# A change to a kernel

A Trainium2 kernel in Tile. Each change is traced through the code before it is run; then its result is given, and at the end why.

## The inputs

From the reference program:

~~~python
D_MODEL = 2048
BATCH = 1
SEQ = 512
DEPTH = 1
GRID_W = 64
N_MIXERS = 2
N_NA_LAYERS = (DEPTH + N_MIXERS - 1) // N_MIXERS
N_MLA_LAYERS = DEPTH // N_MIXERS
RMS_EPS = 1e-6
NA_HEADS = 16
NA_HEAD_DIM = 128
NA_WIDTH = NA_HEADS * NA_HEAD_DIM
NA_KH_MAX = 8
NA_KW = 16
MLA_HEADS = 16
Q_LORA_RANK = 512
KV_LORA_RANK = 512
QK_NOPE_DIM = 128
QK_ROPE_DIM = 64
QK_HEAD_DIM = QK_NOPE_DIM + QK_ROPE_DIM
V_HEAD_DIM = 128
MLA_WIDTH = MLA_HEADS * V_HEAD_DIM
MLA_IN_DIM = Q_LORA_RANK + KV_LORA_RANK + QK_ROPE_DIM + MLA_WIDTH
ROPE_THETA = 10000.0
Q_BLOCK = 128
kernel_name = "hybrid_na_mla_sandwich_encoder"
_drawn_inputs = setup_inputs
def setup_inputs(seed: int = 0) -> dict:
    key = jax.random.key(seed)
    ks = jax.random.split(key, 13)
    def w(k, shape, fan_in):
        return jax.random.normal(k, shape, jnp.float32) * fan_in ** -0.5
    def gain(k, shape):
        return 1.0 + 0.05 * jax.random.normal(k, shape, jnp.float32)
    return {
        "x": jax.random.normal(ks[0], (BATCH, SEQ, D_MODEL), jnp.float32),
        "norm_pre": gain(ks[1], (DEPTH, D_MODEL)),
        "norm_post": gain(ks[2], (DEPTH, D_MODEL)),
        "na_w_in": w(ks[3], (N_NA_LAYERS, D_MODEL, 4 * NA_WIDTH), D_MODEL),
        "na_rpb": 0.1 * jax.random.normal(ks[4], (N_NA_LAYERS, NA_HEADS, 2 * NA_KH_MAX - 1, 2 * NA_KW - 1), jnp.float32),
        "na_w_out": w(ks[5], (N_NA_LAYERS, NA_WIDTH, D_MODEL), NA_WIDTH),
        "mla_w_in": w(ks[6], (N_MLA_LAYERS, D_MODEL, MLA_IN_DIM), D_MODEL),
        "mla_q_norm": gain(ks[7], (N_MLA_LAYERS, Q_LORA_RANK)),
        "mla_w_q_b": w(ks[8], (N_MLA_LAYERS, Q_LORA_RANK, MLA_HEADS * QK_HEAD_DIM), Q_LORA_RANK),
        "mla_kv_norm": gain(ks[9], (N_MLA_LAYERS, KV_LORA_RANK)),
        "mla_w_kv_b": w(ks[10], (N_MLA_LAYERS, KV_LORA_RANK, MLA_HEADS * (QK_NOPE_DIM + V_HEAD_DIM)), KV_LORA_RANK),
        "mla_w_out": w(ks[11], (N_MLA_LAYERS, MLA_WIDTH, D_MODEL), MLA_WIDTH),
    }
def setup_inputs(seed=0):
    import zlib
    import numpy as np
    out = dict(_drawn_inputs(seed))
    spreads = {}
    factors = {}
    for name, (base, spread) in spreads.items():
        noise = np.random.default_rng([zlib.crc32(name.encode()), seed]).standard_normal(out[name].shape)
        drawn = base * np.exp(spread * noise) if base else spread * noise
        out[name] = jnp.asarray(drawn.astype(out[name].dtype))
    for name, factor in factors.items():
        out[name] = (out[name] * factor).astype(out[name].dtype)
    return out
~~~

## The kernel

This version passes the check below. Lines that stand in the diff are not repeated here, as marked.

~~~python
from contextlib import ExitStack
import numpy as np
import concourse.bass as bass
import concourse.tile as tile
from concourse import mybir
from concourse._compat import with_exitstack
from concourse.masks import make_identity
F32 = mybir.dt.float32
F32R = mybir.dt.float32r
AF = mybir.ActivationFunctionType
ALU = mybir.AluOpType
P = 128
D = 2048
L = 512
GRID_W = 64
ROWS = L // GRID_W
HEADS = 16
HD = 128
KW = 16
KT = D // P
# ... lines 21 to 189 stand in the diff
                scalar=-3.0e38,
# ... lines 191 to 217 stand in the diff
            (2, 1, 0, o[:, P : 3 * P]),
            (1, 0, 1, o[:, 0 : 2 * P]),
# ... lines 220 to 226 stand in the diff
                if j == 0:
# ... lines 228 to 393 stand in the diff
            lo = min(max(col - KW // 2, 0), GRID_W - KW)
# ... lines 395 to 402 stand in the diff
    x2 = np.asarray(x).reshape(L, D)
# ... lines 404 to 415 stand in the diff
        "x": x2,
# ... lines 417 to 423 stand in the diff
    feeds = {k: np.ascontiguousarray(v) for k, v in feeds.items()}
    nc = bacc.Bacc("TRN2", target_bir_lowering=False, num_devices=1)
    aps = {k: nc.dram_tensor(f"in_{k}", v.shape, mybir.dt.from_np(v.dtype), kind="ExternalInput").ap() for k, v in feeds.items()}
    out = nc.dram_tensor("out", (L, D), F32, kind="ExternalOutput").ap()
    with tile.TileContext(nc) as tc:
        na_block(tc, *(aps[k] for k in ("xT", "x", "gpre", "gpost", "w_in", "w_out", "rpb", "mask")), out)
    r = run_bass_kernel_spmd(nc, [{f"in_{k}": v for k, v in feeds.items()}], core_ids=[0])
    return r.results[0]["out"].reshape(1, L, D)
~~~

## The check

Each version is built for the chip and then run in the instruction-level simulator with its race detector on. The run must end, and the outputs must be finite and agree with the reference within bounds. A version can fail by a data race, a semaphore race, a deadlock, NaN or inf, wrong values, a read of memory that it has not written, or a refusal by the build. The simulator fills memory that was never written with NaN and refuses most reads of bytes that still belong to an earlier tile. Tile gives a tile its slot at its first write; tiles of one tag take their slots in the order in which the code first writes them, while other ready work may be reordered; a deadlock over slots is found when the kernel is built.

## Change 1, to the kernel above

~~~diff
--- before.py
+++ after.py
@@ -21,169 +21,328 @@
 EPS = 1e-6
 SCALE = HD ** -0.5
 NEG = -1.0e30
-CK = 2
 TBL = 48
-NBIG = 26
 WARM = 8
 SHIFT = P // 2
-STEPS = (
-    (("q", 0), ("k", 0), ("z", 0), ("q", 1)),
-    None,
-    (("k", 1), ("z", 1), ("q", 2), ("k", 2)),
-    (("z", 2), ("q", 3), ("k", 3), ("z", 3)),
-)
+NSTEP = HEADS // 2
+NPASS = 7
+KH = KT // 2
+SLOTS = NPASS * KH
+A11, S1, A12, N2, A22, N4, N3 = range(NPASS)
+B11, B12, B21, B22 = range(4)
+NRAW = 4
+AHEAD = 2
 @with_exitstack
 def na_block(ctx: ExitStack, tc: tile.TileContext, xT, x, gpre, gpost, w_in, w_out, rpb, mask, out):
     nc = tc.nc
     PSUM = bass.MemoryType.PSUM
     cp = ctx.enter_context(tc.tile_pool(name="cp", bufs=1))
     wp = ctx.enter_context(tc.tile_pool(name="wp", bufs=3))
-    hp = ctx.enter_context(tc.tile_pool(name="hp", bufs=KT))
-    ap = ctx.enter_context(tc.tile_pool(name="ap", bufs=2))
-    sp = ctx.enter_context(tc.tile_pool(name="sp", bufs=2))
+    ag = ctx.enter_context(tc.tile_pool(name="ag", bufs=1))
+    ap = ctx.enter_context(tc.tile_pool(name="ap", bufs=4))
+    sp = ctx.enter_context(tc.tile_pool(name="sp", bufs=1))
     pm = ctx.enter_context(tc.tile_pool(name="pm", bufs=1, space=PSUM))
-    px = ctx.enter_context(tc.tile_pool(name="px", bufs=1, space=PSUM))
-    def big(name, dt=F32):
-        return ap.tile([P, L], dt, tag="big", name=name, bufs=NBIG)
+    px = ctx.enter_context(tc.tile_pool(name="px", bufs=2, space=PSUM))
+    dp = ctx.enter_context(tc.tile_pool(name="dp", bufs=1, space=bass.MemoryType.DRAM))
+    def small(tag, name, dt=F32):
+        return ap.tile([P, L], dt, tag=tag, name=name)
+    def pair(name):
+        return ap.tile([P, 2, L], F32, tag="c", name=name, bufs=6)
+    halves = {}
+    def pair_half(i):
+        if i % 2 == 0:
+            halves[i] = pair(f"yg{i}")
+        return halves[i - i % 2][:, i % 2, :]
     gcol = cp.tile([P, KT], F32, name="gcol")
     nc.scalar.dma_start(gcol, gpre)
     nc.scalar.preload_act_table_set("exp_and_others")
-    ones = cp.tile([P, P], F32, name="ones")
-    nc.vector.memset(ones, 1.0)
+    ident = cp.tile([P, P], F32, name="ident")
+    make_identity(nc, ident)
     warm = px.tile([P, P], F32, tag="T", name="warm")
     for i in range(WARM):
-        nc.tensor.matmul(warm, ones, ones, start=True, stop=True)
-    def load_bias(h):
-        raw = sp.tile([P, 7 * TBL + 32], F32, tag="braw", name=f"braw{h}", bufs=1)
-        src = bass.AP(rpb.tensor, rpb.offset + h * 15 * TBL, [[1, 16], [TBL, 8], [1, 7 * TBL + 32]])
-        nc.sync.dma_start(raw, src)
-        bm = sp.tile([P, 3, 256], F32, tag="bm", name=f"bm{h}")
-        rev = bass.AP(raw.tensor, raw.offset + 7 * TBL + 31, [raw.ap[0], [-1, 32], [-TBL, 8]])
-        for i in range(3):
-            nc.vector.tensor_tensor(
-                bm[:, i, :].rearrange("p (a b) -> p a b", b=8),
-                rev,
-                mask_sb[:, i, :].rearrange("p (a b) -> p a b", b=8),
-                ALU.add,
-            )
-        return bm
-    def load_w(src, n, name):
-        raw = wp.tile([P, CK, L], F32, tag="raw", name=f"raw_{name}")
-        nc.sync.dma_start(raw[:, :n, :], src)
-        return raw
-    def split_w(raw, n, name):
-        hi = wp.tile([P, CK, L], F32R, tag="hi", name=f"hi_{name}")
-        lo = wp.tile([P, CK, L], F32R, tag="lo", name=f"lo_{name}")
-        nc.scalar.copy(hi[:, :n, :], raw[:, :n, :])
-        nc.vector.tensor_tensor(lo[:, :n, :], raw[:, :n, :], hi[:, :n, :].bitcast(F32), ALU.subtract)
-        return hi, lo
-    def split(src, name, alloc=None):
-        alloc = alloc or (lambda nm: big(nm, F32R))
-        hi, lo = alloc(f"{name}h"), alloc(f"{name}l")
+        nc.tensor.matmul(warm, ident, ident, start=True, stop=True)
+    mhalf = cp.tile([P, 4], F32, name="mhalf")
+    nc.gpsimd.memset(mhalf, -0.5)
+    mask_sb = cp.tile([P, 3, 32], F32, name="mask_sb")
+    edge = {}
+    for i, zero in ((0, slice(0, 64)), (3, slice(192, 256))):
+        edge[i] = cp.tile([P, 256], F32, name=f"edge{i}")
+        nc.gpsimd.memset(edge[i][:, zero], 0.0)
+    rc = cp.tile([P, 4], F32, name="rc")
+    part = cp.tile([P, 4, 4], F32, name="part")
+    ms = cp.tile([P, 4], F32, name="ms")
+    A = {(k, o): ag.tile([P, 2, 256], F32R, tag=f"a{k}_{o}", name=f"a{k}_{o}") for k in range(KH) for o in range(NPASS)}
+    T = [cp.tile([P, L], F32, name=f"t{k}") for k in range(KH)]
+    def load_t(step, q, k):
+        nc.sync.dma_start(T[k], w_in[step, q, k])
+    def add_t(step, q, k):
+        nc.gpsimd.dma_start(T[k], w_in[step, q, k], accum_op=ALU.add)
+    X = {}
+    def load_x(k, half):
+        kk, late = k % KH, k >= KH
+        if k not in X:
+            if late:
+                X[k] = small("v" if kk < 4 else "z", f"x{k}")
+            elif kk < 4:
+                X[k] = small("qk", f"x{k}")
+            else:
+                if kk % 2 == 0:
+                    X["c", kk] = pair(f"x{k}")
+                X[k] = X["c", kk - kk % 2][:, kk % 2, :]
+        hs = slice(256 * half, 256 * half + 256)
+        nc.sync.dma_start(X[k][:, hs], xT[k][:, hs])
+    def scale_x(k, half):
+        t = X[k][:, 256 * half : 256 * half + 256]
+        nc.scalar.activation(t, t, AF.Copy, scale=gcol[:, k : k + 1])
+        return t
+    def split_a(src, k, o):
+        hi, lo = A[k, o][:, 0, :], A[k, o][:, 1, :]
         nc.scalar.copy(hi, src)
         nc.vector.tensor_tensor(lo, src, hi.bitcast(F32), ALU.subtract)
+    def prep_a(o, k):
+        x0, x1 = (X.get(k), X.get(k + KH))
+        h0, h1 = slice(0, 256), slice(256, 512)
+        if o == A11:
+            split_a(scale_x(k, 0), k, o)
+        elif o == S1:
+            a, b = scale_x(k, 1), scale_x(k + KH, 1)
+            s = sp.tile([P, 256], F32, tag=f"p{1 + k % 2}", name=f"s1_{k}")
+            nc.vector.tensor_tensor(s, a, b, ALU.subtract)
+            split_a(s, k, o)
+        elif o == A12:
+            split_a(scale_x(k + KH, 0), k, o)
+            nc.vector.tensor_tensor(x0[:, h1], x0[:, h0], x0[:, h1], ALU.subtract)
+        elif o == N2:
+            nc.vector.tensor_tensor(x0[:, h0], x1[:, h1], x0[:, h1], ALU.add)
+            split_a(x0[:, h0], k, o)
+        elif o == A22:
+            split_a(x1[:, h1], k, o)
+        elif o == N4:
+            nc.vector.tensor_tensor(x0[:, h0], x1[:, h0], x0[:, h0], ALU.subtract)
+            split_a(x0[:, h0], k, o)
+        else:
+            split_a(x0[:, h1], k, o)
+    x_v = x.rearrange("(r c) d -> c r d", c=GRID_W)
+    out_v = out.rearrange("(r c) d -> c r d", c=GRID_W)
+    def square_x(i):
+        j, n = divmod(i, 4)
+        ns = slice(n * L, (n + 1) * L)
+        t = sp.tile([P, L], F32, tag=("bm", "braw")[i % 2], name=f"sq{i}")
+        if j == 0:
+            nc.sync.dma_start(t[0:64, :], x_v[56:64, :, ns])
+            nc.sync.dma_start(t[64:128, :], x_v[0:8, :, ns])
+        else:
+            nc.sync.dma_start(t, x_v[16 * j - 8 : 16 * j + 8, :, ns])
+        return lambda: nc.scalar.activation(t, t, AF.Square, accum_out=part[:, j, n : n + 1])
+    def rstd():
+        nc.vector.reduce_sum(ms, part, axis=mybir.AxisListType.X)
+        nc.vector.tensor_scalar(ms, ms, 1.0 / D, EPS, ALU.mult, ALU.add)
+        nc.gpsimd.tensor_tensor(rc, ms, mhalf, ALU.pow)
+    NIN = NSTEP * SLOTS
+    NOUT = 4 * KT
+    N = NIN + NOUT
+    def where(m):
+        return m // SLOTS, m % SLOTS // KH, m % KH
+    def is_raw(m):
+        return m >= NIN or where(m)[1] in (2, 5)
+    raws, at_prep = {}, {}
+    seq = [m for m in range(N) if is_raw(m)]
+    for i, m in enumerate(seq):
+        e = max(m - 6, seq[i - NRAW] if i >= NRAW else 0)
+        at_prep.setdefault(e, []).append(m)
+    def load_raw(m):
+        raws[m] = wp.tile([P, L], F32, tag="raw", name=f"raw{m}", bufs=NRAW)
+        if m < NIN:
+            step, p, k = where(m)
+            src = w_in[step, B21 if p == 2 else B22, k]
+        else:
+            n, k = divmod(m - NIN, KT)
+            src = w_out[n, k]
+        nc.sync.dma_start(raws[m], src)
+    W = {}
+    def prep(m):
+        if m < NIN:
+            step, p, k = where(m)
+            if step == 0:
+                prep_a(p, k)
+        src = raws.pop(m) if is_raw(m) else T[k]
+        hi = wp.tile([P, L], F32R, tag="hi", name=f"hi{m}")
+        lo = wp.tile([P, L], F32R, tag="lo", name=f"lo{m}")
+        nc.scalar.copy(hi, src)
+        nc.vector.tensor_tensor(lo, src, hi.bitcast(F32), ALU.subtract)
+        W[m] = (hi, lo)
+        if m < NIN:
+            if p == 0:
+                add_t(step, B12, k)
+            elif p == 1:
+                add_t(step, B22, k)
+            elif p == 3:
+                add_t(step, B21, k)
+            elif p == 4:
+                load_t(step, B12, k)
+                add_t(step, B22, k)
+            elif p == 6 and step + 1 < NSTEP:
+                load_t(step + 1, B11, k)
+        for r in at_prep.get(m, ()):
+            load_raw(r)
+    U, C = {}, {}
+    def chain(p):
+        return "XYXYZYZ"[p]
+    def mm_in(m):
+        step, p, k = where(m)
+        c = chain(p)
+        if p in (0, 1, 4) and k == 0:
+            b = (step + (c == "Y")) % 2
+            U[c] = [pm.tile([P, L], F32, tag=f"u{2 * b + s}", name=f"u{step}{c}{s}") for s in range(2)]
+        hi, lo = W.pop(m)
+        a = A[k, p]
+        ops = [(a[:, i, s * P : (s + 1) * P], w, s) for i, w in ((0, hi), (1, hi), (0, lo)) for s in range(2)]
+        if k == KH - 1:
+            ops.sort(key=lambda op: op[2])
+        seen = set()
+        for n, (l, r, s) in enumerate(ops):
+            nc.tensor.matmul(
+                U[c][s],
+                l,
+                r,
+                start=p in (0, 1, 4) and k == 0 and s not in seen,
+                stop=k == KH - 1 and n in (2, 5),
+                skip_group_check=True,
+            )
+            seen.add(s)
+        if k == KH - 1:
+            combine(step, p)
+    def combine(step, p):
+        u = U[chain(p)]
+        c = C.setdefault(step, {})
+        if p == 0:
+            c["12"] = pair(f"s1_{step}")
+            for s in range(2):
+                nc.scalar.copy(c["12"][:, s, :], u[s])
+        elif p == 1:
+            c["21"] = pair(f"s5_{step}")
+            for s in range(2):
+                nc.scalar.copy(c["21"][:, s, :], u[s])
+        elif p == 2:
+            c["11"] = pair(f"c11_{step}")
+            for s in range(2):
+                if step:
+                    nc.scalar.activation(c["11"][:, s, :], u[s], AF.Copy, scale=rc[:, s : s + 1])
+                else:
+                    nc.scalar.copy(c["11"][:, s, :], u[s])
+        elif p == 3:
+            c["22"] = pair(f"e_{step}")
+            for s in range(2):
+                nc.vector.tensor_tensor(c["22"][:, s, :], u[s], c["12"][:, s, :], ALU.subtract)
+            nc.vector.tensor_tensor(c["21"], c["22"], c["21"], ALU.subtract)
+        elif p == 4:
+            for s in range(2):
+                nc.vector.tensor_tensor(c["22"][:, s, :], u[s], c["22"][:, s, :], ALU.add)
+        elif p == 5:
+            for s in range(2):
+                nc.vector.tensor_tensor(c["12"][:, s, :], u[s], c["12"][:, s, :], ALU.subtract)
+            for s in range(2):
+                if step == 0:
+                    scale_c(c["11"], s, 0)
+                scale_c(c["12"], s, 0)
+        else:
+            for s in range(2):
+                nc.vector.tensor_tensor(c["21"][:, s, :], u[s], c["21"][:, s, :], ALU.subtract)
+                nc.vector.tensor_tensor(c["22"][:, s, :], c["22"][:, s, :], u[s], ALU.subtract)
+            for s in range(2):
+                scale_c(c["21"], s, 2)
+            for s in range(2):
+                scale_c(c["22"], s, 2)
+    def scale_c(t, s, j):
+        nc.scalar.activation(t[:, s, :], t[:, s, :], AF.Copy, scale=rc[:, j + s : j + s + 1])
+    T_of, q_of, k_of, z_of, v_of, bm_of, s_of, p_of, pt_of, col_of, g_of = ({} for _ in range(11))
+    graw = dp.tile([HEADS, P, L], F32, name="graw")
+    def split_v(pr, half):
+        src = C[pr][("12", "22")[half]][:, :, 0:256]
+        hi = ap.tile([P, 2, 256], F32R, tag="v", name=f"vh{pr}_{half}")
+        lo = ap.tile([P, 2, 256], F32R, tag="v", name=f"vl{pr}_{half}")
+        nc.scalar.copy(hi, src)
+        nc.vector.tensor_tensor(lo, src, hi.bitcast(F32), ALU.subtract)
+        v_of[pr, half] = (hi, lo)
+    def turn(h, kind):
+        pr, b = divmod(h, 2)
+        cols, at = (("12", "22"), 256 + b * P) if kind == "z" else (("11", "21"), 2 * b * P + (kind == "k") * P)
+        t = px.tile([P, L], F32, tag="T", name=f"t{kind}{h}")
+        for j in range(4):
+            src = C[pr][cols[j // 2]][:, j % 2, at : at + P]
+            if j:
+                dst = t[:, j * P - SHIFT : (j + 1) * P - SHIFT]
+            else:
+                dst = bass.AP(t.tensor, t.offset + L - SHIFT, [t.ap[0], [SHIFT - L, 2], [1, SHIFT]])
+            nc.tensor.transpose(dst, src, ident)
+        T_of[h, kind] = t
+    def split_q(h):
+        t = T_of.pop((h, "q"))
+        hi, lo = small("qk", f"q{h}h", F32R), small("qk", f"q{h}l", F32R)
+        nc.scalar.activation(hi, t, AF.Copy, scale=SCALE)
+        nc.vector.scalar_tensor_tensor(lo, t, SCALE, hi.bitcast(F32), ALU.mult, ALU.subtract)
+        q_of[h] = (hi, lo)
+    def split(t, name):
+        hi, lo = small("qk", f"{name}h", F32R), small("qk", f"{name}l", F32R)
+        nc.scalar.copy(hi, t)
+        nc.vector.tensor_tensor(lo, t, hi.bitcast(F32), ALU.subtract)
         return hi, lo
-    def mm3(o, a, b, start, stop):
-        ah, al = a
-        bh, bl = b
-        nc.tensor.matmul(o, ah, bh, start=start, stop=False)
-        nc.tensor.matmul(o, ah, bl, start=False, stop=False)
-        nc.tensor.matmul(o, al, bh, start=False, stop=stop)
-    xr, hT = {}, {}
-    def load_x(k, eng):
-        xr[k] = big(f"xr{k}")
-        eng.dma_start(xr[k], xT[k])
-    def take_x(k):
-        hi = hp.tile([P, L], F32R, tag="hi", name=f"hth{k}")
-        lo = hp.tile([P, L], F32R, tag="lo", name=f"htl{k}")
-        nc.scalar.activation(hi, xr[k], AF.Copy, scale=gcol[:, k : k + 1])
-        nc.vector.scalar_tensor_tensor(
-            lo, xr[k], gcol[:, k : k + 1], hi.bitcast(F32), ALU.mult, ALU.subtract
+    def split_k(h):
+        k_of[h] = split(T_of.pop((h, "k")), f"k{h}")
+    def gate0(h):
+        t = T_of[h, "z"]
+        a, m = small("z", f"za{h}"), small("z", f"zm{h}")
+        nc.scalar.activation(a, t, AF.Abs)
+        nc.scalar.activation(m, t, AF.Relu, scale=-1.0)
+        z_of[h] = (a, m)
+    def gate1(h):
+        a, m = z_of[h]
+        nc.scalar.activation(a, a, AF.Tanh, scale=0.5)
+        nc.scalar.activation(m, m, AF.Exp, scale=-1.0)
+    def gate2(h):
+        a, m = z_of[h]
+        nc.vector.scalar_tensor_tensor(a, a, 1.0, m, ALU.add, ALU.mult)
+        nc.vector.tensor_tensor(m, T_of.pop((h, "z")), a, ALU.mult)
+        z_of[h] = m
+    def load_bias(h):
+        raw = sp.tile([P, L], F32, tag="braw", name=f"braw{h}")
+        src = bass.AP(rpb.tensor, rpb.offset + h * 15 * TBL, [[1, 16], [TBL, 8], [1, 7 * TBL + 32]])
+        nc.sync.dma_start(raw[:, 0 : 7 * TBL + 32], src)
+        bm_of[h] = (raw, sp.tile([P, 3, 256], F32, tag="bm", name=f"bm{h}"))
+    def bias(h, i):
+        raw, bm = bm_of[h]
+        rev = bass.AP(raw.tensor, raw.offset + 7 * TBL + 31, [raw.ap[0], [-1, 32], [-TBL, 8]])
+        nc.vector.tensor_tensor(
+            bm[:, i, :].rearrange("p (a b) -> p a b", b=8),
+            rev,
+            mask_sb[:, i, :].unsqueeze(2).to_broadcast([P, 32, 8]),
+            ALU.add,
         )
-        hT[k] = (hi, lo)
-    def square_x(k):
-        nc.scalar.activation(xr[k], xr[k], AF.Square)
-        if k:
-            nc.gpsimd.tensor_tensor(xr[0], xr[0], xr[k], ALU.add)
-    rstd_b = cp.tile([P, L], F32, name="rstd_b")
-    rc = cp.tile([P, 4], F32, name="rc")
-    def rstd_columns():
-        acc = xr[0]
-        pc = px.tile([P, 4], F32, tag="T", name="pc")
-        for t in range(4):
-            nc.tensor.matmul(pc[:, t : t + 1], acc[:, t * P : (t + 1) * P], ones[:, 0:1], start=True, stop=True)
-        ms = cp.tile([P, 4], F32, name="ms")
-        nc.vector.tensor_scalar(ms, pc, 1.0 / D, EPS, ALU.mult, ALU.add)
-        nc.gpsimd.tensor_tensor(rc, ms, mhalf, ALU.pow)
-    def rstd_rows():
-        dg = big("dg")
-        for t in range(4):
-            nc.vector.tensor_scalar(dg[:, t * P : (t + 1) * P], ident, rc[:, t : t + 1], None, ALU.mult)
-        pb = px.tile([P, L], F32, tag="O", name="pb")
-        nc.tensor.matmul(pb, ones, dg, start=True, stop=True)
-        nc.scalar.copy(rstd_b, pb)
-    q_of, k_of, z_of, bm_of, s_of, p_of, pt_of, g_of = ({} for _ in range(8))
-    v_of = {}
-    def evac(kind, ps, h):
-        t = big(f"{kind}{h}")
-        for dst, src in ((slice(0, L - SHIFT), slice(SHIFT, L)), (slice(L - SHIFT, L), slice(0, SHIFT))):
-            if kind == "q":
-                nc.vector.scalar_tensor_tensor(t[:, dst], ps[:, src], SCALE, rstd_b[:, src], ALU.mult, ALU.mult)
-            else:
-                nc.vector.tensor_tensor(t[:, dst], ps[:, src], rstd_b[:, src], ALU.mult)
-        if kind == "q":
-            q_of[h] = split(t, f"q{h}")
-        elif kind == "k":
-            k_of[h] = split(t, f"k{h}")
-        else:
-            z_of[h] = t
-    def evac_v(ps, j, grp):
-        hi, lo = big(f"v{grp}_{j}h", F32R), big(f"v{grp}_{j}l", F32R)
-        s = rc[:, j : j + 1]
-        nc.scalar.activation(hi, ps, AF.Copy, scale=s)
-        nc.vector.scalar_tensor_tensor(lo, ps, s, hi.bitcast(F32), ALU.mult, ALU.subtract)
-        v_of[grp, j] = (hi, lo)
-    def gate(h):
-        z = z_of[h]
-        e = big(f"e{h}")
-        nc.scalar.activation(e, z, AF.Exp, scale=-1.0)
-        nc.vector.tensor_scalar(e, e, 1.0, None, ALU.add)
-        nc.vector.reciprocal(e, e)
-        nc.vector.tensor_tensor(z, z, e, ALU.mult)
     WIN = {0: (0, 64), 1: (64, 256), 2: (192, 0), 3: (256, 192)}
     VALID = {0: (64, 256), 1: (0, 256), 2: (0, 256), 3: (0, 192)}
-    def scores(h):
+    def scores(h, a):
         qh, ql = q_of[h]
         kh, kl = k_of[h]
-        for a, order in ((0, (0, 1)), (1, (3, 2))):
-            s = px.tile([P, L], F32, tag="S", name=f"s{h}_{a}", bufs=2)
-            for i in order:
-                tok, col = WIN[i]
-                mm3(
-                    s[:, col : col + 256],
-                    (qh[:, i * P : (i + 1) * P], ql[:, i * P : (i + 1) * P]),
-                    (kh[:, tok : tok + 256], kl[:, tok : tok + 256]),
-                    True,
-                    True,
+        s = px.tile([P, L], F32, tag="S", name=f"s{h}_{a}")
+        for i in ((0, 1), (3, 2))[a]:
+            tok, col = WIN[i]
+            for n, (l, r) in enumerate(((qh, kh), (qh, kl), (ql, kh))):
+                nc.tensor.matmul(
+                    s[:, col : col + 256], l[:, i * P : (i + 1) * P], r[:, tok : tok + 256], start=n == 0, stop=n == 2
                 )
-            s_of[h, a] = s
-    def softmax(h):
-        bm = bm_of[h]
-        mx = sp.tile([P, 4], F32, tag="mx", name=f"mx{h}")
-        sm = sp.tile([P, 4], F32, tag="sm", name=f"sm{h}")
-        nm = sp.tile([P, 4], F32, tag="nm", name=f"nm{h}")
-        rs = sp.tile([P, 4], F32, tag="rs", name=f"rs{h}")
-        for i in (0, 1, 3, 2):
+        s_of[h, a] = s
+    def add_bias(h, a):
+        if a == 0:
+            col_of[h] = [sp.tile([P, 4], F32, tag=t, name=f"{t}{h}") for t in ("mx", "sm", "nm", "rs")]
+        mx, _, nm, _ = col_of[h]
+        for i in ((0, 1), (3, 2))[a]:
             lo, hi = VALID[i]
             base = 256 * (i % 2)
-            if i in (0, 3):
-                p = edge[i]
-            else:
-                p = sp.tile([P, 256], F32, tag=f"p{i}", name=f"p{h}_{i}")
+            p = edge[i] if i in (0, 3) else sp.tile([P, 256], F32, tag=f"p{i}", name=f"p{h}_{i}")
             nc.vector.tensor_tensor_reduce(
                 out=p[:, lo:hi],
-                in0=s_of[h, i // 2][:, base + lo : base + hi],
-                in1=bm[:, (0, 1, 1, 2)[i], lo:hi],
+                in0=s_of[h, a][:, base + lo : base + hi],
+                in1=bm_of[h][1][:, (0, 1, 1, 2)[i], lo:hi],
                 op0=ALU.add,
                 op1=ALU.max,
                 scale=1.0,
@@ -191,27 +350,33 @@
                 accum_out=mx[:, i : i + 1],
             )
             p_of[h, i] = p
-        nc.vector.tensor_scalar(nm, mx, -1.0, None, ALU.mult)
-        for i in (0, 1, 3, 2):
+        c = slice(2 * a, 2 * a + 2)
+        nc.vector.tensor_scalar(nm[:, c], mx[:, c], -1.0, None, ALU.mult)
+    def exps(h, a):
+        _, sm, nm, rs = col_of[h]
+        for i in ((0, 1), (3, 2))[a]:
             lo, hi = VALID[i]
-            p = p_of[h, i]
-            nc.scalar.activation(
-                p[:, lo:hi], p[:, lo:hi], AF.Exp, bias=nm[:, i : i + 1], accum_out=sm[:, i : i + 1]
-            )
-        nc.vector.reciprocal(rs, sm)
-        for i in (0, 1, 3, 2):
+            p = p_of[h, i][:, lo:hi]
+            nc.scalar.activation(p, p, AF.Exp, bias=nm[:, i : i + 1], accum_out=sm[:, i : i + 1])
+        c = slice(2 * a, 2 * a + 2)
+        nc.vector.reciprocal(rs[:, c], sm[:, c])
+    def norm(h, a):
+        rs = col_of[h][3]
+        for i in ((0, 1), (3, 2))[a]:
             lo, hi = VALID[i]
-            p = p_of[h, i]
-            nc.vector.tensor_scalar(p[:, lo:hi], p[:, lo:hi], rs[:, i : i + 1], None, ALU.mult)
-    def p_tiles(h, a):
+            p = p_of[h, i][:, lo:hi]
+            nc.scalar.activation(p, p, AF.Copy, scale=rs[:, i : i + 1])
+    def turn_p(h, a):
         src = (((0, 0), (3, 1), (0, 1), (1, 0)), ((1, 1), (2, 0), (2, 1), (3, 0)))[a]
-        pt = px.tile([P, L], F32, tag="T", name=f"pt{h}_{a}")
+        t = px.tile([P, L], F32, tag="T", name=f"pt{h}_{a}")
         for j, (i, half) in enumerate(src):
-            p = p_of[h, i]
-            nc.tensor.transpose(pt[:, j * P : (j + 1) * P], p[:, half * P : (half + 1) * P], ident)
-        pt_of[h, a] = split(pt, f"pt{h}_{a}")
+            nc.tensor.transpose(t[:, j * P : (j + 1) * P], p_of[h, i][:, half * P : (half + 1) * P], ident)
+        T_of[h, a] = t
+    def split_p(h, a):
+        pt_of[h, a] = split(T_of.pop((h, a)), f"pt{h}_{a}")
     def pv(h):
-        o = px.tile([P, L], F32, tag="O", name=f"o{h}")
+        o = px.tile([P, L], F32, tag="T", name=f"o{h}")
+        pr, b = divmod(h, 2)
         first = True
         for j, a, half, dst in (
             (0, 0, 0, bass.AP(o.tensor, o.offset, [o.ap[0], [3 * P, 2], [1, P]])),
@@ -220,7 +385,7 @@
             (3, 1, 1, o[:, 2 * P : 4 * P]),
         ):
             ph, pl = pt_of[h, a]
-            vh, vl = (t[:, (h % 4) * P : (h % 4 + 1) * P] for t in v_of[h // 4, j])
+            vh, vl = (t[:, j % 2, b * P : (b + 1) * P] for t in v_of[pr, j // 2])
             m = slice(half * 256, half * 256 + 256)
             for n, (l, r) in enumerate(((vh, ph), (vh, pl), (vl, ph))):
                 rr = r[:, m]
@@ -228,166 +393,167 @@
                     rr = rr.rearrange("p (a b) -> p a b", b=P)
                 nc.tensor.matmul(dst, l, rr, start=first, stop=(j == 3 and n == 2), skip_group_check=True)
                 first = False
-        g = ap.tile([P, L], F32, tag="g", name=f"g{h}", bufs=HEADS)
-        nc.vector.tensor_tensor(g, o, z_of[h], ALU.mult)
-        g_of[h] = g
-    def attend(h):
-        return (
-            lambda: (scores(h), softmax(h)),
-            lambda: gate(h),
-            lambda: p_tiles(h, 0),
-            lambda: p_tiles(h, 1),
-            lambda: pv(h),
-        )
-    NCH = KT // CK
+        T_of[h, "o"] = o
+    def gated(h):
+        g = z_of[h]
+        nc.vector.scalar_tensor_tensor(g, T_of.pop((h, "o")), 0.5, g, ALU.mult, ALU.mult)
+        if h >= HEADS - 2:
+            g_of[h] = g
+    def keep_g(h):
+        if h < HEADS - 2:
+            nc.sync.dma_start(graw[h], z_of[h])
+    G = {}
+    def split_g(h):
+        if h in g_of:
+            g = g_of[h]
+        else:
+            g = small("z", f"gr{h}")
+            nc.sync.dma_start(g, graw[h])
+        def go():
+            k, o = h % KH, h // KH
+            hi, lo = (
+                ag.tile([P, 2, 256], F32R, tag=f"a{k}_{2 * o + i}", name=f"g{h}_{i}").rearrange("p a b -> p (a b)")
+                for i in range(2)
+            )
+            nc.scalar.copy(hi, g)
+            nc.vector.tensor_tensor(lo, g, hi.bitcast(F32), ALU.subtract)
+            G[h] = (hi, lo)
+        return go
     beside = {}
+    def at(m, f, *args):
+        beside.setdefault(m, []).append(lambda: f(*args))
+    HEAD = (
+        (0, turn, "k"),
+        (1, split_k),
+        (1, turn, "q"),
+        (2, split_q),
+        (2, turn, "z"),
+        (3, gate0),
+        (3, scores, 0),
+        (4, gate1),
+        (5, scores, 1),
+        (5, add_bias, 0),
+        (6, gate2),
+        (7, exps, 0),
+        (8, add_bias, 1),
+        (10, exps, 1),
+        (12, norm, 0),
+        (13, norm, 1),
+        (15, turn_p, 0),
+        (16, split_p, 0),
+        (17, turn_p, 1),
+        (18, split_p, 1),
+        (20, pv),
+        (21, gated),
+        (23, keep_g),
+    )
+    def when(h, c):
+        pr, b = divmod(h, 2)
+        base = (pr + 1) * SLOTS
+        return base + c + (3, 26)[b] if pr < NSTEP - 1 else base + (1, 8)[b] + c * 3 // 10
     for h in range(HEADS):
-        step = min(4 * (h // 4) + 2 + h % 4, 16)
-        at = (-4, 0, -2, -1, 1) if h == HEADS - 2 else (0, 0, 2, 3, 4)
-        for c, f in zip(at, attend(h)):
-            beside.setdefault(NCH * step + c, []).append(f)
-    for h, c in ((HEADS - 2, 2), (HEADS - 1, 5)):
-        beside.setdefault(NCH * 16 + c, []).append(lambda h=h: split_g(h))
-    def run_beside(at):
-        for f in beside.get(at, ()):
-            f()
-    load_x(0, nc.sync)
-    ident = cp.tile([P, P], F32, name="ident")
-    make_identity(nc, ident)
-    mhalf = cp.tile([P, 4], F32, name="mhalf")
-    nc.gpsimd.memset(mhalf, -0.5)
-    mask_sb = cp.tile([P, 3, 256], F32, name="mask_sb")
-    edge = {}
-    for i, zero in ((0, slice(0, 64)), (3, slice(192, 256))):
-        edge[i] = cp.tile([P, 256], F32, name=f"edge{i}")
-        nc.gpsimd.memset(edge[i][:, zero], 0.0)
-    ahead, squared = 1, 0
-    for step in range(16):
-        grp = step // 4
-        units = STEPS[step % 4]
-        h0 = 4 * grp
-        plan = [1, 1] + [CK] * ((KT - 2) // CK) if step == 0 else [CK] * (KT // CK)
-        banks = [pm.tile([P, L], F32, tag=f"u{u}", name=f"u{u}_{step}") for u in range(4)]
-        def take(u):
-            if units is None:
-                evac_v(banks[u], u, grp)
-            else:
-                evac(units[u][0], banks[u], h0 + units[u][1])
-        k0 = 0
-        for c, n in enumerate(plan):
-            raw = load_w(w_in[step, k0 : k0 + n].rearrange("k p c -> p k c"), n, f"{step}_{c}")
-            if step == 0:
-                while ahead < min(KT, 2 * (k0 + n)):
-                    load_x(ahead, nc.sync)
-                    ahead += 1
-                for k in range(k0, k0 + n):
-                    take_x(k)
-            hi, lo = split_w(raw, n, f"{step}_{c}")
-            if step == 0:
-                while squared < (KT if k0 + n == KT else k0):
-                    square_x(squared)
-                    squared += 1
-            if step == 0 and c == 4:
-                nc.sync.dma_start(mask_sb, mask)
-            if c == 5:
-                bm_of[h0 + step % 4] = load_bias(h0 + step % 4)
-            if step == 0 and c == 0:
-                for a, b in ((hi, 0), (hi, 1), (lo, 0)):
-                    for u in range(4):
-                        nc.tensor.matmul(
-                            banks[u], a[:, 0, u * P : (u + 1) * P], hT[0][b], start=a is hi and b == 0, stop=False
-                        )
-                k0 += n
-                continue
-            for u in range(4):
-                cs = slice(u * P, (u + 1) * P)
-                for j in range(n):
-                    k = k0 + j
-                    if units is None:
-                        w = (hi[:, j, :], lo[:, j, :])
-                        mm3(banks[u], tuple(t[:, cs] for t in hT[k]), w, k == 0, k == KT - 1)
-                    else:
-                        mm3(banks[u], (hi[:, j, cs], lo[:, j, cs]), hT[k], k == 0, k == KT - 1)
-                if c == len(plan) - 1:
-                    if step:
-                        take(u)
-                    elif u == 0:
-                        rstd_columns()
-                    elif u == 2:
-                        rstd_rows()
-            k0 += n
-            run_beside(NCH * step + c)
-        if step == 0:
-            for u in range(4):
-                take(u)
-    g_split = {}
-    def split_g(h):
-        def alloc(nm):
-            return hp.tile([P, L], F32R, tag="hi" if nm.endswith("h") else "lo", name=f"s{nm}")
-        g_split[h] = split(g_of[h], f"g{h}", alloc)
-    for h in range(HEADS - 2):
-        split_g(h)
-    part = cp.tile([P, 4, 4], F32, name="part")
+        for c, f, *args in HEAD:
+            at(when(h, c), f, h, *args)
+        last = h == HEADS - 1
+        at(when(h, 0) - (2 if last else 11), load_bias, h)
+        for i in range(3):
+            at(when(h, 0) - (0 if last else 7 - i), bias, h, i)
+    for pr in range(NSTEP):
+        at((pr + 1) * SLOTS - 4, split_v, pr, 0)
+        at((pr + 1) * SLOTS + 2, split_v, pr, 1)
+    done = {}
+    def fetch_g(h):
+        done[h] = split_g(h)
+    for h in range(HEADS):
+        if h < HEADS - 2:
+            m = NIN - SLOTS + 17 + 3 * h if h < HEADS - 4 else NIN + h - HEADS + 4
+            at(m, fetch_g, h)
+            at(m + 4, lambda h=h: done.pop(h)())
+        else:
+            at(when(h, 23), lambda h=h: split_g(h)())
+    for i in range(16):
+        pending = {}
+        def begin(i=i):
+            pending[i] = square_x(i)
+        at(12 + 2 * i, begin)
+        at(16 + 2 * i, lambda i=i: pending.pop(i)())
+    at(47, rstd)
+    at(40, lambda: nc.sync.dma_start(mask_sb, mask))
     ms3 = cp.tile([P, 4], F32, name="ms3")
     msy = cp.tile([P, 4], F32, name="msy")
     rcy = cp.tile([P, 4], F32, name="rcy")
-    out_v = out.rearrange("(r c) d -> c r d", c=GRID_W)
-    x_v = x.rearrange("(r c) d -> c r d", c=GRID_W)
-    yg, xres = {}, {}
-    for n in range(4):
-        banks = [pm.tile([P, L], F32, tag=f"u{t}", name=f"y{t}_{n}") for t in range(4)]
-        ns = slice(n * L, (n + 1) * L)
-        gb = big(f"gpost{n}")
-        nc.gpsimd.dma_start(gb, gpost[ns].partition_broadcast(P))
-        ws = {}
-        def mm_out(t, c):
-            ts = slice(t * P, (t + 1) * P)
-            hi, lo = ws[c]
-            for j in range(CK):
-                k = c * CK + j
-                gh, gl = g_split[k]
-                mm3(banks[t], (gh[:, ts], gl[:, ts]), (hi[:, j, :], lo[:, j, :]), k == 0, k == KT - 1)
-        tail = 3 if n == 3 else 0
-        for c in range(NCH):
-            src = w_out[c * CK * P : (c + 1) * CK * P, ns].rearrange("(k p) c -> p k c", p=P)
-            ws[c] = split_w(load_w(src, CK, f"o{n}_{c}"), CK, f"o{n}_{c}")
-            if c < NCH - tail:
+    yg, xres, gb, Y = {}, {}, {}, {}
+    def spare(i, name):
+        return ag.tile([P, L], F32, tag=f"a{i % KH}_{A22 + i // KH}", name=name)
+    def mm_out(m, ts):
+        n, k = divmod(m - NIN, KT)
+        if k == 0:
+            Y[n] = [pm.tile([P, L], F32, tag=f"u{t}", name=f"y{n}_{t}") for t in range(4)]
+        hi, lo = W[m]
+        gh, gl = G[k]
+        for t in ts:
+            tsl = slice(t * P, (t + 1) * P)
+            for i, (l, r) in enumerate(((gh, hi), (gl, hi), (gh, lo))):
+                nc.tensor.matmul(Y[n][t], l[:, tsl], r, start=k == 0 and i == 0, stop=k == KT - 1 and i == 2)
+    def finish(n, t):
+        col = slice(t, t + 1)
+        bank = Y[n][t]
+        y = yg[n, t] = spare(16 + n * 4 + t, f"yg{n}_{t}") if n < 2 else pair_half(n * 4 + t)
+        nc.scalar.activation(y, bank, AF.Square, accum_out=part[:, t, n : n + 1])
+        if n == 2:
+            nc.vector.reduce_sum(ms3[:, col], part[:, t, 0:3], axis=mybir.AxisListType.X)
+            nc.vector.tensor_scalar(ms3[:, col], ms3[:, col], 1.0 / D, EPS, ALU.mult, ALU.add)
+        if n == 3:
+            nc.vector.tensor_scalar(msy[:, col], part[:, t, 3:4], 1.0 / D, ms3[:, col], ALU.mult, ALU.add)
+            nc.gpsimd.tensor_tensor(rcy[:, col], msy[:, col], mhalf[:, 0:1], ALU.pow)
+        nc.vector.tensor_tensor(y, bank, gb[n], ALU.mult)
+        if n == 3:
+            for q in range(4):
+                r = xres[t, q]
+                if q == 1:
+                    nc.scalar.activation(yg[q, t], yg[q, t], AF.Copy, scale=rcy[:, col])
+                    nc.gpsimd.tensor_tensor(r, yg[q, t], r, ALU.add)
+                else:
+                    nc.vector.scalar_tensor_tensor(r, yg[q, t], rcy[:, col], r, ALU.mult, ALU.add)
+                eng = nc.scalar if t == 3 and q % 2 else nc.sync
+                eng.dma_start(out_v[16 * t : 16 * t + 16, :, q * L : (q + 1) * L], r)
+    def load_res(t, q):
+        xres[t, q] = spare(4 * t + q, f"xres{t}_{q}")
+        nc.sync.dma_start(xres[t, q], x_v[16 * t : 16 * t + 16, :, q * L : (q + 1) * L])
+    for k in range(KH):
+        load_x(k, 0)
+        load_t(0, B11, k)
+    for m in range(-AHEAD, N):
+        if m + AHEAD < N:
+            prep(m + AHEAD)
+        if 0 <= m < KH:
+            load_x(m, 1)
+            load_x(m + KH, 1)
+        elif KH <= m < 2 * KH:
+            load_x(m, 0)
+        if m < 0:
+            continue
+        if m < NIN:
+            mm_in(m)
+        else:
+            n, k = divmod(m - NIN, KT)
+            if k == 4:
+                gb[n] = T[n]
+                nc.sync.dma_start(gb[n], gpost[n * L : (n + 1) * L].partition_broadcast(P))
+            if n == 2 and k % 4 == 3:
+                for q in range(4):
+                    load_res(k // 4, q)
+            if k < KT - 2:
+                mm_out(m, range(4))
+            elif k == KT - 1:
                 for t in range(4):
-                    mm_out(t, c)
-            if n == 0:
-                run_beside(NCH * 16 + c)
-            if n == 2 and c % 2 == 1:
-                t = c // 2
-                for m in range(4):
-                    xres[t, m] = big(f"xres{t}_{m}")
-                    nc.sync.dma_start(xres[t, m], x_v[16 * t : 16 * t + 16, :, m * L : (m + 1) * L])
-        for t in range(4):
-            for c in range(NCH - tail, NCH):
-                mm_out(t, c)
-            col = slice(t, t + 1)
-            sq = big(f"ysq{n}_{t}")
-            nc.scalar.activation(sq, banks[t], AF.Square, accum_out=part[:, t, n : n + 1])
-            if n == 2:
-                nc.vector.reduce_sum(ms3[:, col], part[:, t, 0:3], axis=mybir.AxisListType.X)
-                nc.vector.tensor_scalar(ms3[:, col], ms3[:, col], 1.0 / D, EPS, ALU.mult, ALU.add)
-            if n == 3:
-                nc.vector.tensor_scalar(msy[:, col], part[:, t, 3:4], 1.0 / D, ms3[:, col], ALU.mult, ALU.add)
-                nc.gpsimd.tensor_tensor(rcy[:, col], msy[:, col], mhalf[:, 0:1], ALU.pow)
-            y = ap.tile([P, L], F32, tag="g", name=f"yg{n}_{t}", bufs=HEADS)
-            nc.vector.tensor_tensor(y, banks[t], gb, ALU.mult)
-            yg[n, t] = y
-            if n == 3:
-                for m in range(4):
-                    r = xres[t, m]
-                    if m == 1:
-                        nc.scalar.activation(yg[m, t], yg[m, t], AF.Copy, scale=rcy[:, col])
-                        nc.gpsimd.tensor_tensor(r, yg[m, t], r, ALU.add)
-                    else:
-                        nc.vector.scalar_tensor_tensor(r, yg[m, t], rcy[:, col], r, ALU.mult, ALU.add)
-                    eng = nc.scalar if t == 3 and m % 2 else nc.sync
-                    eng.dma_start(out_v[16 * t : 16 * t + 16, :, m * L : (m + 1) * L], r)
+                    mm_out(m - 1, [t])
+                    mm_out(m, [t])
+                    finish(n, t)
+        for f in beside.get(m, ()):
+            f()
 def _mask():
-    m = np.full((P, 3, GRID_W // 2, ROWS), NEG, np.float32)
+    m = np.full((P, 3, GRID_W // 2), NEG, np.float32)
     for typ, i in ((0, 0), (1, 1), (2, 3)):
         for c in range(16):
             col = 16 * i + c
@@ -395,8 +561,8 @@
             for kc in range(32):
                 key = 16 * i - 8 + kc
                 if lo <= key < lo + KW and 0 <= key < GRID_W:
-                    m[c * ROWS : (c + 1) * ROWS, typ, kc, :] = 0.0
-    return np.ascontiguousarray(m.reshape(P, 3, 256))
+                    m[c * ROWS : (c + 1) * ROWS, typ, kc] = 0.0
+    return m
 def kernel(x, norm_pre, norm_post, na_w_in, na_rpb, na_w_out, **unused):
     import concourse.bacc as bacc
     from concourse.bass_utils import run_bass_kernel_spmd
@@ -404,12 +570,14 @@
     xT = x2.reshape(ROWS, GRID_W, KT, P).transpose(2, 3, 1, 0).reshape(KT, P, L)
     xT = np.roll(xT, SHIFT, axis=2)
     gpre = np.asarray(norm_pre)[0].reshape(KT, P).T
-    w5 = np.asarray(na_w_in)[0].reshape(KT, P, 4, HEADS, HD)
-    w_in = []
-    for step in range(16):
-        units = STEPS[step % 4] or [("v", j) for j in range(4)]
-        w_in.append(np.concatenate([w5[:, :, "qkvz".index(a), 4 * (step // 4) + j] for a, j in units], axis=-1))
-    w_in = np.stack(w_in)
+    w5 = np.asarray(na_w_in)[0].reshape(2, KH, P, 4, NSTEP, 2, HD)
+    w_in = np.empty((NSTEP, 2, 2, KH, P, L), np.float32)
+    for half in range(2):
+        for side, units in enumerate((((0, 0), (1, 0), (0, 1), (1, 1)), ((2, 0), (2, 1), (3, 0), (3, 1)))):
+            for i, (kind, b) in enumerate(units):
+                w_in[:, half, side, :, :, i * HD : (i + 1) * HD] = w5[half, :, :, kind, :, b].transpose(2, 0, 1, 3)
+    w_in = w_in.reshape(NSTEP, 4, KH, P, L)
+    w_out = np.asarray(na_w_out)[0].reshape(KT, P, 4, L).transpose(2, 0, 1, 3)
     rpb = np.pad(np.asarray(na_rpb)[0][:, ::-1, ::-1], ((0, 0), (0, 0), (8, TBL - 39)))
     feeds = {
         "xT": xT,
@@ -417,7 +585,7 @@
         "gpre": gpre,
         "gpost": np.asarray(norm_post)[0],
         "w_in": w_in,
-        "w_out": np.asarray(na_w_out)[0],
+        "w_out": w_out,
         "rpb": rpb,
         "mask": _mask(),
     }
~~~

### Trace

1. Hunks in order.
- Constants and pools: 2x2-block seven-product projection (`NPASS = 7`, `KH = 8`, `SLOTS = 56`). Pools `ag` (56 tags, 2048 B each), `ap`, `sp`, `px` at bufs 2, DRAM `dp`. Tiles `T[0..7]`, `rc`, `part`, `ms`.
- `prep_a`, `load_raw`, `prep`, `mm_in`, `combine`: input splits, weight sums by accumulating DMA, PSUM tags `u0`–`u3`, pairs on tag `c` (6 slots).
- Attention helpers: `turn`, `gate0..2`, `add_bias`, `exps`, `norm`, `turn_p`; tags `T`, `S`, `qk`, `z`, `v`.
- `pv`, `gated`, `keep_g`, `split_g`: spill to `graw`, G tiles over `a{k}_{o}` tags.
- `HEAD`, `when`, `beside`: placement by slot number m; `at(47, rstd)`.
- Output stage: `finish`, `spare`, `pair_half`, main loop.
- Host: mask without the last axis, new `w_in` and `w_out` layouts.

2. Does SBUF fit? ag 56*2048 = 114688. T 16384. raw 4*2048 = 8192, hi and lo 12288. `qk`, `z`, `v` 24576; `c` 6*4096 = 24576. sp 3072+2048+1024+1024 = 7168 plus four columns, about 128. cp: gcol 64, ident 512, mask 384, edges 2048, small columns about 256. The sum is 211264 B. The Trainium skill's SBUF page gives about 208 KiB = 212992 B usable, so it fits narrowly. PSUM holds four `u` tags plus two each of `T` and `S`, eight banks.

3. Is the block algebra right? Write A11..A22 as a,b,c,d and B11..B22 as e,f,g,h. X: ae, then +bg, gives C11. Y: (c-d)(e+f), then +(d+a-c)(e+f+h), then +(b-d-a+c)h. Z: d(e+f+g+h), then +(a-c)(f+h). `"12"` = Y - ae = af+bh. `"21"` = Z - (N2 product - ae) = ce+dg. `"22"` = af+(d+a-c)h - (a-c)(f+h) = cf+dh. All four are correct. The T sums follow: B11, +B12, +B22, +B21, then reload B12, +B22. The host orders q0,k0,q1,k1 and v0,v1,z0,z1, matching `at` in `turn`.

4. Does a pass accumulate into the right bits? `start` is set only at passes 0, 1, 4 with k = 0, once per bank. The PSUM page allows a synchronised read in the middle of a group, and `stop` has no hardware effect. X/Z use `u{2b}` with b = step%2 and Y the other two, so the next X takes Y's banks after pass 5.

5. Are x halves present before `prep_a`? prep(8) runs at m=6, while `load_x(0, 1)` and `load_x(8, 1)` were issued at m=0. prep(16) runs at m=14, with `load_x(8, 0)` at m=8. For raw weights, the first m=16 is loaded at prep(10); from m=20 on they load after the prep that frees a slot. Closed by `e = max(m - 6, ...)`.

6. Can tag `c` lock up? In step s, slot +23 asks for a seventh pair while four of step s-1 remain. Those are released by `turn` of the second head at +26 to +28, which needs `T` and `qk` slots freed by `pv` and `gated` of the first head, at +23 and +24. None needs the new `"11"`, so that copy is merely delayed.

7. Who writes `rc`, and before which read? The only writer is `nc.gpsimd.tensor_tensor(rc, ms, mhalf, ALU.pow)` in `rstd`, registered by `at(47, rstd)`. The first reads are in `combine`. At step 0, pass 2 takes `nc.scalar.copy`, with no `rc`. Pass 5 does
`if step == 0: scale_c(c["11"], s, 0)` and `scale_c(c["12"], s, 0)`, with `scale=rc[:, j + s : j + s + 1]`.
At which m? `where(47)` = (0, 47//8 = 5, 7). So `mm_in(47)` meets `k == KH - 1` and calls `combine(0, 5)` within m=47.

8. Which comes first within m=47? The loop body is `prep(m + AHEAD)`, then `mm_in(m)`, and last `for f in beside.get(m, ()): f()`. Thus the four scale activations are traced before `rstd`. Could anything else fill `rc`? It is made by `rc = cp.tile([P, 4], F32, name="rc")`; no memset and no DMA names it. Could Tile move `rstd` ahead? Dependencies follow traced accesses: an earlier read and a later write make a write-after-read, which keeps the write behind the read. The read therefore has no producer on any schedule.

9. Are the squares themselves complete? i=15 begins at 42 and finishes at 46, so `part` is full by the end of m=46. Only the placement of `rstd` relative to pass 5 is wrong. Pass 6 (m=55) and all later steps read `rc` after it is written.

10. Remaining places. `split_v(0, 0)` is at 52, after x tiles in `v` end at prep(47). Tag `z` peaks at four at m=421 and m=449 and drains at 422 and 452. G tiles for heads 8–15 take `a{k}_2` and `a{k}_3`; the earliest goes in at 437, after m=423. G[15] is made at 462 and first used at 463. `fetch_g(13)` at 449 follows `keep_g(13)` at 441. At k=15 of an output pass a fourth `hi` waits for matmuls of m-1 that do not need it. In `turn`, j=0 puts its halves at 448 and 0, undoing the roll; the builder's view of that two-run transpose output is not printed, so nothing rests on it.

11. Weighing. The certain fault is the scale operand `rc` read at m=47 before any write to it. No other tile shares the slot of `rc` in pool `cp`, so this read touches bytes never written. If it were let through, NaN would reach `"11"` and `"12"` of step 0, but the unwritten read comes first. A build refusal over the transpose shape is only possible. The forecast is a failure by a read of memory that was never written.

Verdict before the run: it reads memory that it has not written, or goes out of bounds (chance of passing: 4 in 100).

### Result

The version read memory that it had not written, or went out of bounds.

~~~text
RuntimeError: Attempt to read data for sbuf tensor rc_102 (id: 12) accessed memory that's uninitialized
~~~

## Trying a fix

Steps 7 and 8 found this fault: `rc_102` in the message is the `rc` that `scale_c` reads in `combine(0, 5)` at m=47, before `at(47, rstd)` runs. The write has to precede that slot, yet follow the last square, finished at m=46.

~~~diff
--- before.py
+++ after.py
@@ -478,5 +478,5 @@
         at(12 + 2 * i, begin)
         at(16 + 2 * i, lambda i=i: pending.pop(i)())
-    at(47, rstd)
+    at(46, rstd)
     at(40, lambda: nc.sync.dma_start(mask_sb, mask))
     ms3 = cp.tile([P, 4], F32, name="ms3")
~~~

At m=46 the list already holds the finish of square 15, registered earlier, so `rstd` sees a full `part` and writes `rc` before `mm_in(47)` calls `combine(0, 5)`. No tile or byte is added. The build already accepted slots and transpose shapes, as the run reached the simulator. What remains is a later race or wrong value in the attention or output stages, which the first fault kept from running; their order and indices recount cleanly. Chance of passing: 86 in 100.

The patched version passed the check.

The pass confirms that `rstd` at m=46 runs after the last square and before `combine(0, 5)`; the patched version was not run on a chip. The patch cures the fault: the scale operand now has a producer, and it adds only that needed order. It gives up no part of the change. Moving the step-0 scaling of pass 5 past `rstd`, but before `split_v` at 52, would be another place to mend.

## Why change 1 failed

Tile derives dependencies from traced accesses, so a read traced before the only write has no producer; that rule, with the order of the loop body, decides the case. Before the change, `rstd_columns()` was called at `u == 0` of step 0's last chunk, and every use of `rc` came after it.

A chip would be harmed (not run): nothing makes the activations wait for `rstd`, so `"11"` and `"12"` of step 0 would be scaled by whatever SBUF held.

The trace in hindsight. The trace's forecast was right, by the real cause. Steps 7 and 8 decided it: slot 47 for both, and `beside` run after `mm_in`.

Step 10 has two slips. "x tiles in `v` end at prep(47)": `v` holds `X[8]` to `X[11]`, last read by pass N4 at prep(43); prep(47) is the last for the `z` tiles. Tag `z` "drains at 422 and 452": the second peak first frees a slot at 450, where `gate2(14)` last reads its `a` tile. Neither touches the verdict.

Recounting step 2 gives the same 211264 B. Step 10 left the two-run transpose output open; the build of the failing version and the pass of the patched version settle that the builder and simulator accept it. No second fault showed.

To carry over. When work is placed by slot number beside a main loop, check at each shared slot whether the loop body or the side work is traced first, and that a write of every tile's bytes is traced before their first read. If that write moves earlier, check that its own inputs are still written before it.
